# A change to a kernel

A Trainium2 kernel in Tile. Each change is traced through the code before it is run; then its result is given, and at the end why.

## The inputs

From the reference program:

~~~python
D_MODEL = 1024
BATCH = 1
SEQ = 1024
DEPTH = 1
CTX_LEN = 256
GRID_W = 64
D_MIX = 1024
HEAD_DIM = 64
N_Q_HEADS = 8
N_KV_HEADS = 2
Q_PER_KV = N_Q_HEADS // N_KV_HEADS
D_ATTN = N_Q_HEADS * HEAD_DIM
D_KV = N_KV_HEADS * HEAD_DIM
N_GM_GROUPS = 8
GM_GROUP_DIM = 64
D_GM = N_GM_GROUPS * GM_GROUP_DIM
CHUNK = 128
Q_BLOCK = 128
D_IN = D_ATTN + 2 * D_KV + 2 * D_GM
ROPE_THETA = 10000.0
N_EXPERTS = 16
CAPACITY_FACTOR = 2
EXPERT_FF = 2048
EPS = 1e-6
kernel_name = "hybrid_gqa_gmlp_ecmoe_dit_layer"
_drawn_inputs = setup_inputs
def setup_inputs(seed: int = 0) -> dict:
    key = jax.random.key(seed)
    ks = jax.random.split(key, 21)
    f32 = jnp.float32
    L = DEPTH
    def nrm(k, shape, s):
        return jax.random.normal(k, shape, f32) * s
    return {
        "x": nrm(ks[0], (BATCH, SEQ, D_MODEL), 1.0),
        "c": nrm(ks[1], (BATCH, D_MODEL), 1.0),
        "ctx": nrm(ks[2], (BATCH, CTX_LEN, D_MODEL), 1.0),
        "c_ctx": nrm(ks[3], (D_MODEL,), 1.0),
        "w_mod": nrm(ks[4], (L, D_MODEL, 6 * D_MODEL), D_MODEL ** -0.5),
        "b_mod": nrm(ks[5], (L, 6 * D_MODEL), 0.02),
        "g_mix": 1.0 + nrm(ks[6], (L, D_MODEL), 0.02),
        "g_ffn": 1.0 + nrm(ks[7], (L, D_MODEL), 0.02),
        "w_in": nrm(ks[8], (L, D_MODEL, D_IN), D_MODEL ** -0.5),
        "q_gain": 1.0 + nrm(ks[9], (L, HEAD_DIM), 0.02),
        "k_gain": 1.0 + nrm(ks[10], (L, HEAD_DIM), 0.02),
        "v_gain": 1.0 + nrm(ks[11], (L, D_GM), 0.02),
        "w_s": nrm(ks[12], (L, N_GM_GROUPS, CHUNK, CHUNK), CHUNK ** -0.5),
        "b_s": 1.0 + nrm(ks[13], (L, N_GM_GROUPS, CHUNK), 0.02),
        "w_out": nrm(ks[14], (L, D_MIX, D_MODEL), D_MIX ** -0.5),
        "w_router": nrm(ks[15], (L, D_MODEL, N_EXPERTS), D_MODEL ** -0.5),
        "w1": nrm(ks[16], (L, N_EXPERTS, D_MODEL, EXPERT_FF), D_MODEL ** -0.5),
        "w3": nrm(ks[17], (L, N_EXPERTS, D_MODEL, EXPERT_FF), D_MODEL ** -0.5),
        "w2": nrm(ks[18], (L, N_EXPERTS, EXPERT_FF, D_MODEL), EXPERT_FF ** -0.5),
        "g_final": 1.0 + nrm(ks[19], (D_MODEL,), 0.02),
    }
def setup_inputs(seed=0):
    import zlib
    import numpy as np
    out = dict(_drawn_inputs(seed))
    spreads = {}
    factors = {'ctx': 4.481,
     'g_mix': 2.947,
     'g_ffn': 2.778,
     'q_gain': 8.0,
     'k_gain': 8.0,
     'v_gain': 4.111,
     'b_s': 3.405,
     'g_final': 2.832}
    for name, (base, spread) in spreads.items():
        noise = np.random.default_rng([zlib.crc32(name.encode()), seed]).standard_normal(out[name].shape)
        drawn = base * np.exp(spread * noise) if base else spread * noise
        out[name] = __import__('jax').numpy.asarray(drawn.astype(out[name].dtype))
    for name, factor in factors.items():
        out[name] = (out[name] * factor).astype(out[name].dtype)
    return out
~~~

## The kernel

This version passes the check below. Parts that the changes do not touch are left out, as marked.

~~~python
from contextlib import ExitStack
from itertools import chain, cycle
import concourse.bass as bass
import concourse.tile as tile
from concourse import mybir
from concourse._compat import with_exitstack
F32 = mybir.dt.float32
F32R = mybir.dt.float32r
BF = mybir.dt.bfloat16
I32 = mybir.dt.int32
AF = mybir.ActivationFunctionType
OP = mybir.AluOpType
AX = mybir.AxisListType
PSUM = bass.MemoryType.PSUM
P = 128
D = 1024
S = 1024
CTX = 256
NT = S // P
NC = CTX // P
NK = NT + NC
DJ = D // P
HD = 64
NQ = 8
NKV = 2
QPK = NQ // NKV
NE = 16
CAP = 128
# ... lines 29 to 37 left out
def layer(ctx: ExitStack, tc: tile.TileContext, a, out, dbg=None):
    nc = tc.nc
    dbg = dbg or {}
    def pool(name, bufs=1, side=None, **kw):
        return tc.alloc_tile_pool(name=name, bufs=bufs, side=side, reuse_waits="tile", **kw)
# ... lines 43 to 45 left out
    rawp = pool("rawp", 2, side="right")
    whl = pool("whl", 6, side="right")
    def w_pair():
        return [[whl.tile([P, 2, 512], F32R, name=n) for n in ("whi", "wlo")] for _ in range(2)]
    def w_part(pair, jj):
        return [w[:, jj % 2, :] for w in pair[jj // 2]]
    ident = consts.tile([P, P], F32, name="ident")
    nc.gpsimd.memset(ident, 1.0)
    nc.gpsimd.affine_select(out=ident, in_=ident, compare_op=OP.is_equal, fill=0.0, base=0,
                            pattern=[[-1, P]], channel_multiplier=1)
    sel4 = consts.tile([4, 2], F32, name="sel4")
    nc.vector.tensor_add(sel4, ident[:4, 0:2], ident[:4, 2:4])
# ... lines 58 to 62 left out
    def rsqrt_mean(dst, ss, n, w):
        nc.vector.tensor_scalar(dst, ss, 1.0 / n, EPS, op0=OP.mult, op1=OP.add)
        nc.gpsimd.tensor_tensor(dst, dst, mhalf[:, :w], op=OP.pow)
# ... lines 66 to 70 left out
    modl = consts.tile([P, 32], F32, name="modl")
    B1, B2 = modc[:, 0:8, :], modl[:, 8:16]
    G1 = consts.tile([P, DJ, 2], F32, name="G1")
    G2 = consts.tile([P, DJ], F32, name="G2")
    wr = consts.tile([P, DJ, NE], F32, name="wr")
    brow = consts.tile([P, NE], F32, name="brow")
    affs32 = consts.tile([P, NT + 1, NE], F32, name="affs")
    affs = affs32[:, :NT]
    nc.gpsimd.memset(affs32[:, NT:], 0.0)
    gate = consts.tile([P, NE], F32, name="gate")
    idx = consts.tile([P, NE], I32, name="idx")
    mixp = pool("mixp")
    HA = [mixp.tile([P, 2, DJ, P], F32R, name=f"H{i}") for i in range(2)]
    gms = pool("gms")
    def gm_tiles(dt):
        return [gms.tile([P, 2048], dt, name=f"gm{i}") for i in range(2)]
    kvp = pool("kvp")
# ... lines 88 to 94 stand in the diff
        return [kvp.tile([P, 4, DJ, P], dt, name=n) for n in ("HL1", "HH1")]
    def h_part(w, t):
        return (HA[t // 2][:, t % 2] if t < 4 else HH1[:, t - 4]) if w == 0 else HL[t // 4][:, t % 4]
    psA = pool("psA", 1, space=PSUM)
    xs = pool("xs", 1, side="right")
    mS = tc.manual_schedule()
    mS.__enter__()
    vecs = xs.tile([NV, P], F32, name="vecs")
    nc.scalar.activation(csil[:, 0, 0:1], onec, AF.Silu)
    for r0, n, src in ((0, 8, "c"), (8, 8, "c_ctx")):
        nc.sync.dma_start(vecs[r0:r0 + n], a[src].rearrange("(r p) -> r p", p=P))
    pv = psA.tile([P, 512], F32, name="tp", bufs=3)
    nc.tensor.transpose(pv[:, :16], vecs[:16], ident[:16, :16])
    nc.scalar.activation(csil.rearrange("p j i -> p i j"), pv[:, :16].rearrange("p (i j) -> p i j", i=2), AF.Silu)
    nc.vector.tensor_copy(c4[:, :, 0:2], csil)
    nc.vector.tensor_sub(c4[:, :, 2:4], csil, c4[:, :, 0:2].bitcast(F32))
    def split_to(hi, lo, src, eng=None):
        nc.scalar.copy(hi, src)
        (eng or nc.vector).tensor_tensor(lo, src, hi.bitcast(F32), op=OP.subtract)
    XS = {}
    gm4 = gm_tiles(F32)
    def x_load(kt):
        XS[kt] = gm4[kt // 2 - 2][:, kt % 2 * D:(kt % 2 + 1) * D] if 4 <= kt < 8 else xs.tile(
            [P, D], F32, name="x", bufs=4)
        nc.sync.dma_start(XS[kt], a["x"][kt * P:(kt + 1) * P, :] if kt < NT else
                          a["ctx"][(kt - NT) * P:(kt - NT + 1) * P, :])
    def x_prep(kt):
        x = XS[kt]
# ... lines 123 to 126 left out
        yield
        nc.vector.tensor_scalar(x, x, r, None, op0=OP.mult)
        yield
    def x_steps(kts):
        gs = [x_prep(kt) for kt in kts]
        next(gs[0])
        for g, g2 in zip(gs, gs[1:] + [iter(())]):
            next(g2, None)
            yield
            next(g)
            yield
    LOW_P = ((2, 4, 6), (), ())
    def modulate(g, n, j):
        i = 1 if g == 2 else 0
        pt = psA.tile([P, 512], F32, name="tp", bufs=3)[:, :n * P]
        for t in range(n):
            nc.tensor.transpose(pt[:, t * P:(t + 1) * P], XS[g * 4 + t][:, j * P:(j + 1) * P], ident)
        h = xs.tile([P, 512], F32, name="h", bufs=2)[:, :n * P]
        pv, hv = (w.rearrange("p (t c) -> p t c", t=n) for w in (pt, h))
        parts = [(slice(0, 2), HA[0]), (slice(2, 4), HA[1])] if g == 0 else [(slice(0, n), HH1 if g == 1 else HHC[0])]
        nc.scalar.activation(h, pt, AF.Identity, scale=G1[:, j, i:i + 1], bias=B1[:, j, i:i + 1])
        for t, hi in parts:
            nc.vector.tensor_copy(hi[:, :, j, :], hv[:, t])
        for t, hi in parts:
            (nc.gpsimd if j in LOW_P[g] else nc.vector).tensor_tensor(HL[g][:, t, j, :], hv[:, t], hi[:, :, j, :].bitcast(F32),
                                                                      op=OP.subtract)
    def kv_group(g, side, steps):
        n = 2 if g == 2 else 4
        ps = [psA.tile([P, 512], F32, name="pj", bufs=4) for _ in range(n)]
        if g == 0:
            modulate(g, n, 0)
            modulate(g, n, 1)
            split_to(*wkv2, rkv[:, 2:4, :])
        for j in range(DJ):
# ... lines 161 to 168 left out
            for t in range(n):
                hh = (HHC[0][:, t] if g == 2 else h_part(0, g * 4 + t))[:, j, :]
                hl = HL[g][:, t, j, :]
                nc.tensor.matmul(ps[t][:, :256], hh, wkv[j // 4][0][:, j % 4, :], start=(j == 0), stop=False)
                nc.tensor.matmul(ps[t][:, :256], hh, wkv[j // 4][1][:, j % 4, :], start=False, stop=False)
                nc.tensor.matmul(ps[t][:, :256], hl, wkv[j // 4][0][:, j % 4, :], start=False, stop=(j == DJ - 1))
            for _ in range(steps[j]):
                next(side, None)
        for t in range(n):
            kt = g * 4 + t
            nc.scalar.copy(kraw[:, kt], ps[t][:, :128].rearrange("p (g d) -> p g d", g=NKV))
            nc.scalar.copy(V[:, kt * NKV:(kt + 1) * NKV], ps[t][:, 128:256].rearrange("p (g d) -> p g d", g=NKV))
    pm1 = psA.tile([P, 512], F32, name="pk", bufs=1)[:, :32].rearrange("p (b i) -> p b i", i=2)
    wraw = [rawp.tile([P, 4, 512], F32, name="raw") for _ in range(2)]
# ... lines 183 to 185 left out
    wraw += [rawp.tile([P, 4, 512], F32, name="raw") for _ in range(2)]
# ... lines 187 to 189 left out
    def mod_rows(n):
        jh = n % 2
        if jh == 0:
            XS["pr"] = psA.tile([P, 512], F32, name="pj", bufs=4)
        pr = XS["pr"]
        pair = w_pair()
        if n < 7:
            for h in range(2):
                split_to(*pair[h], wraw[n][:, h * 2:h * 2 + 2, :])
        for jj in range(4):
            j = jh * 4 + jj
            wh, wl = w_part(pair, jj)
            if n == 7:
                split_to(wh, wl, wraw[n][:, jj, :])
            nc.tensor.matmul(pr[:4, :], c4[:, j, :], wh, start=(j == 0), stop=False)
            nc.tensor.matmul(pr[:4, :], c4[:, j, :], wl, start=False, stop=(j == DJ - 1))
    def mod_columns(n, pr):
        mr = xs.tile([P, 512], F32, name="h", bufs=2)[:4]
        nc.vector.tensor_copy(mr, pr[:4, :])
# ... lines 209 to 216 left out
    for kt in range(4):
        x_load(kt)
    pr = None
    for n in range(8):
        mod_rows(n)
        if n == 2:
            pv = psA.tile([P, 512], F32, name="tp", bufs=3)
            nc.tensor.transpose(pv[:, :NV], vecs, ident[:NV, :NV])
            nc.vector.tensor_copy(colv, pv[:, :NV])
            gmixc, gffnc, bmodc, bsc, gfc = (colv[:, i:j] for i, j in ((16, 24), (24, 32), (32, 80), (80, 88), (88, 96)))
        if n % 2 == 0 and n:
            mod_columns(n // 2 - 1, pr)
        pr = XS["pr"]
        if n == 3:
# ... lines 231 to 234 left out
            for kt in range(4, 8):
                x_load(kt)
    wkv = w_pair()
    xst = x_steps(range(4))
    next(xst)
    mod_columns(3, pr)
    for _ in range(2):
# ... lines 242 to 245 left out
    for _ in xst:
# ... lines 247 to 249 left out
    wraw = [rawp.tile([P, 4, 512], F32, name="raw") for _ in range(2)]
# ... lines 251 to 266 left out
    for kt in (8, 9):
# ... lines 268 to 270 left out
    HHC = []
# ... lines 272 to 286 left out
    def at(s, k, f, *args):
        plan.setdefault((s, k), []).append((f, args))
    wst = [wb, [None, None], [None, None]]
    wrest = rawp.tile([P, 4, 512], F32, name="raw")
# ... lines 291 to 299 left out
        for jj in range(4):
# ... lines 301 to 304 left out
    wg = rawp.tile([P, 4, 512], F32, name="raw")
    gs = {}
    def g_load(n):
        if n < 64:
            cb, j = divmod(n, DJ)
            nc.sync.dma_start(wg[:, n % 4, :], a["w_mod"][j * P:(j + 1) * P, 2048 + cb * 512:2560 + cb * 512])
    def g_unit(n):
        cb, j = divmod(n, DJ)
# ... lines 313 to 320 left out
        if j == 2 and cb:
            gs["pm"] = psA.tile([P, 512], F32, name="pk", bufs=1)
            for b_ in range(4):
                nc.tensor.matmul(gs["pm"][:, b_:b_ + 1], gs[cb - 1][:, b_ * P:(b_ + 1) * P], onec, start=True, stop=True)
        if j == 4 and cb:
            c = (cb - 1) * 4
            nc.vector.tensor_tensor(modl[:, c:c + 4], gs["pm"][:, :4], bmodc[:, 16 + c:20 + c], op=OP.add)
# ... lines 328 to 338 left out
    def k_norm(step):
        kv = kraw.rearrange("p t g d -> p (t g) d")
        if step == 0:
            ks["big"] = pq_.tile([P, NK, NKV, HD], F32, name="big")
            ks["ss"] = pq_.tile([P, NK * NKV], F32, name="kss")
            nc.scalar.activation(ks["big"], kraw, AF.Square)
        big, ss = ks["big"], ks["ss"]
        if step == 1:
            nc.vector.tensor_reduce(out=ss, in_=big.rearrange("p t g d -> p (t g) d"), axis=AX.X, op=OP.add)
            rsqrt_mean(ss, ss, HD, NK * NKV)
        if step == 2:
            nc.vector.tensor_tensor(kv, kv, ss.unsqueeze(2).to_broadcast([P, NK * NKV, HD]), op=OP.mult)
        if step == 3:
            nc.vector.tensor_tensor(kv, kv, kgb[:, None, :].to_broadcast([P, NK * NKV, HD]), op=OP.mult)
        if step == 4:
            ks["kr"] = pq_.tile([P, NT, NKV * 2, 32], F32, name="kr")
        tk = big.rearrange("p t g d -> p (t g d)")[:, :NT * 128].rearrange("p (t g s i) -> p t g s i", t=NT, g=NKV, s=2)
        xk = kraw[:, :NT].rearrange("p t g (s i) -> p t g s i", s=2)
        sb = sinT.unsqueeze(2).to_broadcast([P, NT, NKV, 32])
        if step == 4:
            nc.vector.tensor_tensor(ks["kr"], kraw[:, :NT].rearrange("p t g (s i) -> p t (g s) i", s=2),
                                    cosT.unsqueeze(2).to_broadcast([P, NT, NKV * 2, 32]), op=OP.mult)
# ... lines 361 to 367 left out
    def k_pair(t2, step):
        if step == 0:
            kd = ks["kd"] = pq_.tile([P, 2, NKV, 2, HD], F32, name="vp")
            for s_ in range(2):
                kt = t2 * 2 + s_
                src = ks["kr"][:, kt].rearrange("p (g s) i -> p g (s i)", g=NKV) if kt < NT else kraw[:, kt]
                nc.vector.tensor_copy(kd[:, s_], src.unsqueeze(2).to_broadcast([P, NKV, 2, HD]))
        if step == 1:
            pk = psA.tile([P, 512], F32, name="tp", bufs=3)
            ks["pk"] = pk.rearrange("p (g t) -> p g t", g=NKV)
            for s_ in range(2):
                for g in range(NKV):
                    nc.tensor.transpose(pk[:, (g * 2 + s_) * P:(g * 2 + s_ + 1) * P],
                                        ks["kd"][:, s_, g].rearrange("p a d -> p (a d)"), ident)
        kc = K1[:, :, t2 * 2 * P:(t2 + 1) * 2 * P]
        if step == 2:
            nc.scalar.copy(kc, ks["pk"])
        if step == 3:
            nc.vector.tensor_sub(kc[HD:], ks["pk"][HD:], kc[HD:].bitcast(F32))
    for step in range(7):
        at(1 + step, 5, k_norm, step)
    for t2 in range(NK // 2):
        for step in range(4):
            at(9 + t2, 1 + step * 2, k_pair, t2, step)
    def ws_transposed():
        for h in range(2):
            pw = psA.tile([P, 512], F32, name="tp", bufs=3)
            for g in range(4):
                nc.tensor.transpose(pw[:, g * P:(g + 1) * P], wsr[:, h * 4 + g, :], ident)
            nc.scalar.copy(wsT[:, h * 4:h * 4 + 4, :], pw.rearrange("p (g i) -> p g i", g=4))
    at(0, 7, ws_transposed)
    ps = {}
    vst = {}
    def v_norm(t):
        vg = vst[t] = pq_.tile([P, 512], F32, name="vv", bufs=2)
        nc.scalar.activation(vg, ps[t], AF.Gelu)
# ... lines 404 to 412 left out
    def v_mix(t, hf):
        pm = vst["pm", hf] = psA.tile([P, 512], F32, name="tp", bufs=3).rearrange("p (g s d) -> p g s d", g=4, s=2)
        for gg in range(4):
            nc.tensor.matmul(pm[:, gg], wsT[:, hf * 4 + gg, :], vst["vp"][:, hf * 4 + gg], start=True, stop=True)
    def v_bias(t, hf):
        for s_ in range(2):
            nc.vector.tensor_tensor(
                gmall[t + s_].rearrange("p (g d) -> p g d", g=8)[:, hf * 4:hf * 4 + 4, :], vst["pm", hf][:, :, s_, :],
                bsc[:, hf * 4:hf * 4 + 4].unsqueeze(2).to_broadcast([P, 4, 64]), op=OP.add)
# ... lines 422 to 430 left out
    def u_gate(s):
        u = pq_.tile([P, 512], F32, name="vv", bufs=2)
        nc.scalar.activation(u, ps[s], AF.Gelu)
# ... lines 434 to 436 left out
    qall = []
    def q_tables():
        g = qgb[:, None].to_broadcast([P, NT, 2, 32])
        nc.gpsimd.tensor_tensor(cosG, cosT.unsqueeze(2).to_broadcast([P, NT, 2, 32]), g, op=OP.mult)
        nc.gpsimd.tensor_tensor(sinG, sinT.unsqueeze(2).to_broadcast([P, NT, 2, 32]), g, op=OP.mult)
    at(14, 7, q_tables)
    qst = {}
    def q_norm(t):
        if t == 0:
            qst["tmp"] = pq_.tile([P, NK, NKV, HD], F32, name="big").rearrange("p t g d -> p (t g d)")
        sq = qst["tmp"][:, :512]
        nc.scalar.activation(sq, ps[2 * NT + t], AF.Square)
        ss = qst["ss", t] = kvp.tile([P, NQ], F32, name="ss", bufs=2)
        nc.vector.tensor_reduce(out=ss, in_=sq.rearrange("p (h d) -> p h d", h=NQ), axis=AX.X, op=OP.add)
        rsqrt_mean(ss, ss, HD, NQ)
    def q_gain(t):
# ... lines 453 to 459 stand in the diff
            for h in range(NQ):
                nc.scalar.activation(qn[:, h], ps[2 * NT + t][:, h * HD:(h + 1) * HD], AF.Copy,
                                     scale=qst["ss", t][:, h:h + 1])
        else:
            nc.vector.tensor_tensor(qn, ps[2 * NT + t].rearrange("p (h d) -> p h d", h=NQ),
                                    qst["ss", t].unsqueeze(2).to_broadcast([P, NQ, HD]), op=OP.mult)
    def q_rotate(t):
        qn = qst[t]
        xv = qn.rearrange("p h (s i) -> p h s i", s=2)
        if t % 4 == 0:
# ... lines 470 to 489 stand in the diff
    at(10, 0, small_loads)
    hflat = [w.rearrange("p t j c -> p (t j c)") for w in (HL[0], HL[1], HH1)]
    K2 = hflat[0][:, :2560].rearrange("p (g k) -> p g k", g=NKV)
    QAB = [[hflat[0][:, 2560:3072], hflat[0][:, 3072:3584]], [hflat[0][:, 3584:], hflat[1][:, 3584:]]]
    VH, VL = (hflat[i][:, :(1 + 2 * NK * NKV) * HD] for i in (1, 2))
    def k_second(g):
        nc.scalar.copy(K2[:HD, g], K1[:HD, g])
    def k_ones():
        nc.gpsimd.memset(K2[HD:].bitcast(F32), 1.0 / HD)
    def exp_table():
        nc.scalar.activation(junk, onec, AF.Exp)
    def v_ones():
        for w, val in ((VH, 1.0), (VL, 0.0)):
            w = w.rearrange("p (b d) -> p b d", d=HD)
            nc.gpsimd.memset(w[:, ::2, :].bitcast(F32), val)
    def v_split():
        hi, lo = (w.rearrange("p (b d) -> p b d", d=HD)[:, 1::2, :] for w in (VH, VL))
        split_to(hi, lo, V)
    at(17, 1, exp_table)
    at(20, 1, k_ones)
    at(20, 2, k_second, 0)
    at(21, 2, k_second, 1)
    at(23, 7, v_ones)
    at(24, 3, v_split)
    HORD = (0, 2, 1, 3)
    U = {}
# ... lines 516 to 563 stand in the diff
    for sk in ((18, 6), (19, 2), (19, 3), (19, 4), (19, 5), (20, 0)) + tuple(
            (s, k) for s in (20, 21, 22) for k in (2, 4, 6, 7)) + ((23, 0), (23, 3), (23, 4), (23, 5), (23, 6), (23, 6)):
        at(*sk, head0, 1)
    for s in range(NS):
        n, t = divmod(s, NT)
        p = ps[s] = psA.tile([P, 512], F32, name="pj", bufs=4)
        hh, hl = h_part(0, t), h_part(1, t)
        for j in range(DJ):
            hi, lo = w_part(wst[n][j // 4], j % 4)
            nc.tensor.matmul(p, hh[:, j, :], hi, start=(j == 0), stop=False)
            nc.tensor.matmul(p, hh[:, j, :], lo, start=False, stop=False)
            nc.tensor.matmul(p, hl[:, j, :], hi, start=False, stop=(j == DJ - 1))
            for f, args in plan.pop((s, j), ()):
                f(*args)
    for sk in sorted(plan):
        for f, args in plan[sk]:
            f(*args)
    for _ in h0:
        pass
    pa.release()
    pq_.release()
    pb_ = pool("pb", 1)
    q_gain(NT - 1)
    mS.__exit__(None, None, None)
    psA.release()
    def dump(name, tl):
# ... lines 590 to 605 stand in the diff
        nc.vector.tensor_copy(brow, pr[:, :NE])
# ... lines 607 to 613 stand in the diff
        g = u % NKV
        pst = psB.tile([P, 512], F32, name="st", bufs=2)
        nc.tensor.matmul(pst, K1[:, g, kt * P:(kt + 1) * P], QA, start=True, stop=False)
# ... lines 617 to 650 stand in the diff
        nc.sync.dma_start(raw, rows(a["w_out"], jh * 512, 512, cb * 512, 512))
        if later is None:
            pair = w_pair()
# ... lines 654 to 660 stand in the diff
        else:
            later.append(raw)
# ... lines 663 to 672 stand in the diff
            CT["x", t] = CP["p"].tile([P, D], F32, name="xr", bufs=3)
            nc.sync.dma_start(CT["x", t], a["x"][t * P:(t + 1) * P, :])
        if step == 1:
            m = (raw5 if t else rawp).tile([P, 2, DJ, P], F32R, name="raw")
# ... lines 677 to 683 stand in the diff
        if step == 3:
            nc.scalar.copy(mh[:, 4:, :], CT["g"].rearrange("p (j t) -> p j t", j=4))
# ... lines 686 to 713 stand in the diff
    gtp = pool("gtp", side="right")
    raw2 = pool("raw2", 3, side="right")
    raw4 = pool("raw4", 2, side="right")
    raw5 = pool("raw5", 2)
    rt = pool("rt", side="right")
    pe_ = pool("pe", 1, side="right")
    psC = pool("psC", 1, space=PSUM)
    pc_ = pool("pc", 1, side="right")
    w4 = [raw4.tile([P, 4, 512], F32R, name="raw") for _ in range(2)]
    wob[1][1] = [[w[:, h * 2:h * 2 + 2, :] for w in w4] for h in range(2)]
    upper = pc_.tile([P, P], BF, name="upper")
    nc.gpsimd.memset(upper, 1.0)
    nc.gpsimd.affine_select(out=upper, in_=upper, compare_op=OP.is_gt, fill=0.0, base=0,
                            pattern=[[1, P]], channel_multiplier=-1)
    ones_bf = pc_.tile([P, P], BF, name="ones_bf")
    nc.vector.memset(ones_bf, 1.0)
    slots = rt.tile([P, CAP], BF, name="slots")
    nc.gpsimd.iota(slots, pattern=[[1, CAP]], base=1, channel_multiplier=0, allow_small_or_imprecise_dtypes=True)
# ... lines 732 to 737 left out
    nc.vector.tensor_copy(info[:, :, :, 1], pio[:, :, None].to_broadcast([P, NT, NE]))
    def cleaners(x, n):
        d = n // 2
        while d:
# ... lines 742 to 747 left out
            yield
# ... lines 749 to 753 left out
    def sort_chunk(t, src):
# ... lines 755 to 762 left out
        for i in range(n):
# ... lines 764 to 768 left out
            yield
        if t == NT - 1:
            x = pc_.tile([NE, CAP], F32, name="bit", bufs=4)
            for q in range(4):
                (nc.scalar.copy if q == 3 else nc.vector.tensor_copy)(x[:, q * 32:(q + 1) * 32], l[q * 32:q * 32 + NE, :])
            yield
# ... lines 775 to 777 left out
            yield
            l = yield from cleaners(y, 32)
        x = pc_.tile([NE, CAP], F32, name="bit", bufs=4)
        runs(x[:, None, :], l[:, None, :h], l[:, None, CAP - 1:h - 1:-1], h)
        yield
        x = yield from cleaners(x, h)
        if 0 < t < NT - 1:
            y = pc_.tile([NE, CAP], F32, name="bit", bufs=4)
            nc.vector.tensor_tensor(y, TOP["x"], x[:, ::-1], op=OP.max)
            yield
            x = yield from cleaners(y, CAP)
        if t < NT - 1:
            y = pc_.tile([NE, CAP], F32, name="top", bufs=2)
# ... lines 791 to 793 left out
        yield
    def c_cuts(t):
        return ((0, 4), (4, 4)) if t < NT - 1 else ((0, 4), (4, 2), (6, 2))
    def c_proj(t, k, j):
        j0, n = c_cuts(t)[k]
        if j == 0:
            CT["ps", k] = psC.tile([P, 512], F32, name="pj", bufs=3)
        ps, (mh, ml) = CT["ps", k][:, :n * P], CT["m", t]
        c0 = j0 % 4 * P
        hi, lo = (w[:, c0:c0 + n * P] for w in w_part(wob[j0 // 4][j // 4], j % 4))
        nc.tensor.matmul(ps, mh[:, j, :], hi, start=(j == 0), stop=False)
        nc.tensor.matmul(ps, mh[:, j, :], lo, start=False, stop=False)
        nc.tensor.matmul(ps, ml[:, j, :], hi, start=False, stop=(j == DJ - 1))
    def c_half(t, k):
        if k == 0:
            CT["sq", t] = pc_.tile([P, 4], F32, name="sq", bufs=3)
        j0, n = c_cuts(t)[k]
        xh_ = CT["x", t][:, j0 * P:(j0 + n) * P]
        nc.vector.tensor_add(xh_, CT["ps", k][:, :n * P], xh_)
        jk = pc_.tile([P, 512], BF, name="jk", bufs=1)
        k = (0, 1, 3)[k]
        nc.scalar.activation(jk[:, :n * P], xh_, AF.Square, accum_out=CT["sq", t][:, k:k + 1])
    def c_mean(t, k):
        sq = CT["sq", t]
# ... lines 818 to 827 left out
    def c_norm(t):
        xr = CT["x", t]
        nc.sync.dma_start(acc[t * P:(t + 1) * P, :], xr)
        xn = pc_.tile([P, D], F32, name="xn", bufs=2)
        nc.scalar.mul(xn, xr, CT["sq", t][:, 2:3])
        nc.sync.dma_start(xn2d[t * P:(t + 1) * P, :], xn)
    def c_turn(t, k):
        CT["t"] = psC.tile([P, 512], F32, name="tp", bufs=2)
        j0, n = c_cuts(t)[k]
        for jj in range(n):
            nc.tensor.transpose(CT["t"][:, jj * P:(jj + 1) * P], CT["x", t][:, (j0 + jj) * P:(j0 + jj + 1) * P], ident)
    def c_copy(t, k):
        n = c_cuts(t)[k][1]
        CT["xT"] = pc_.tile([P, 4, P], F32, name="xT", bufs=2)
        nc.scalar.copy(CT["xT"][:, :n], CT["t"][:, :n * P].rearrange("p (j t) -> p j t", j=n))
    def c_logits(t, k):
        if k == 0:
            CT["pl", t] = psC.tile([P, 512], F32, name="pr", bufs=3)
        j0, n = c_cuts(t)[k]
        for jj in range(n):
            j = j0 + jj
            nc.tensor.matmul(CT["pl", t][:, :NE], CT["xT"][:, jj, :], wr[:, j, :], start=(j == 0), stop=(j == DJ - 1))
    def c_soft(t, step):
        if step == 0:
            CT["lg"] = lg = pc_.tile([P, NE], F32, name="lg", bufs=2)
            CT["st"] = st = pc_.tile([P, 4], F32, name="stt", bufs=2)
            nc.vector.scalar_tensor_tensor(lg, CT["pl", t][:, :NE], CT["sq", t][:, 2:3], brow, op0=OP.mult, op1=OP.add)
            nc.vector.tensor_reduce(out=st[:, 0:1], in_=lg, axis=AX.X, op=OP.max, negate=True)
            nc.scalar.activation(lg, lg, AF.Exp, bias=st[:, 0:1], accum_out=st[:, 1:2])
        lg, st = CT["lg"], CT["st"]
        if step == 1:
            nc.vector.reciprocal(st[:, 2:3], st[:, 1:2])
            nc.vector.tensor_scalar(affs[:, t, :], lg, st[:, 2:3], None, op0=OP.mult)
        if step > 1 and t == NT - 1:
            if step == 2:
                dst = pc_.tile([P, 32], F32, name="adl")
# ... lines 864 to 866 left out
        if step == 2:
            CT["pT"] = psC.tile([P, 512], F32, name="pr", bufs=3)
            nc.tensor.transpose(CT["pT"][:NE, :P], affs[:, t, :], ident)
        if step == 3:
            dst = pc_.tile([NE, CAP], F32, name="adst", bufs=2)
# ... lines 872 to 874 left out
        for _ in range(n):
# ... lines 876 to 878 left out
    m1, m2, m3, m4 = ((w,) for w in (("mix", "H0"), ("gm", "gm0"), ("mix", "H1"), ("gm", "gm1")))
# ... lines 880 to 901 left out
    raws, after = {}, {}
    PLACE = [ONCE.get(n) for n in range(len(BLK))]
    for n, pl in zip([n for n in range(len(BLK)) if n not in ONCE], chain(FIRST, cycle(TURN))):
# ... lines 905 to 911 left out
    after = {k: [n for p, n in after if p == k] for k, _ in after}
    early, mid, behind = ([n for n in after[None] if any(p in ps for p, _ in PLACE[n])] for ps in (
        ("raw1", "raw2", "pe"), ("mix", "gm", "raw5", "raw4"), ("pd", "raw6")))
    def load(n, gate=None):
        if n >= len(BLK):
            return
        ts = [pools[p].tile([P, 4 // len(PLACE[n]), 512], F32, name=nm) for p, nm in PLACE[n]]
# ... lines 919 to 926 left out
    pairs, freed, held = {}, [], []
# ... lines 928 to 957 left out
    for jj in range(4):
# ... lines 959 to 996 left out
        for f, args in plan.pop((NT, p_), ()):
# ... lines 998 to 1000 left out
    for n, _ in enumerate(CT["last"]):
# ... lines 1002 to 1005 left out
    def parts(dst3, src):
# ... lines 1007 to 1023 left out
    pth = psC.tile([P, 512], F32, name="pr", bufs=3)
# ... lines 1025 to 1029 left out
    pp_ = psC.tile([P, 512], F32, name="pr", bufs=3)
# ... lines 1031 to 1036 left out
    above = pc_.tile([P, 1, NE], BF, name="above")
# ... lines 1038 to 1041 left out
    for _ in range(3):
# ... lines 1043 to 1073 left out
            px = psD.tile([P, 512], F32, name="tp", bufs=2)
# ... lines 1075 to 1086 left out
    XE, G = {}, {}
# ... lines 1088 to 1096 left out
        for jj in range(4):
# ... lines 1098 to 1101 left out
        for jj in range(4):
# ... lines 1103 to 1115 left out
    def h_turn(i):
        G["ph"] = psD.tile([P, 512], F32, name="tp", bufs=2)
        for k in range(4):
            nc.tensor.transpose(G["ph"][:, k * P:(k + 1) * P], G["s"][:, k * P:(k + 1) * P], ident)
# ... lines 1120 to 1125 left out
    def y_scale(e, cb):
        if cb == 0:
            G["ye"] = pe_.tile([P, D], F32, name="ye")
        sl = slice(cb * 512, (cb + 1) * 512)
# ... lines 1130 to 1152 left out
        for hf in range(2):
            G["gfp"].append(psD.tile([P, 512], F32, name="tp", bufs=2))
            nc.scalar.copy(G["gfp"][hf], G["gf"][:, hf * 512:(hf + 1) * 512])
    def z_late(t):
# ... lines 1157 to 1161 left out
        else:
            for hf in range(2):
                sl = slice(hf * 512, (hf + 1) * 512)
# ... lines 1165 to 1180 left out
    for hf in range(2):
# ... lines 1182 to 1212 left out
        pw = psD.tile([P, 512], F32, name="tp", bufs=2)
        for _ in range(n):
            nc.tensor.matmul(pw, XE["w"][:, 0, :P], XE["w"][:, 0, :], start=True, stop=True)
    XE["w"] = pairs[0][0]
    for hf in range(2):
# ... lines 1218 to 1221 left out
    for _ in pst:
# ... lines 1223 to 1263 left out
    for h, (n, hf, i, w, part) in enumerate(HALF):
# ... lines 1265 to 1272 left out
        pr = pairs.pop(h)
# ... lines 1274 to 1277 left out
        if w == "w2":
# ... lines 1279 to 1281 left out
            hi, lo = (x.rearrange("p a b -> p (a b)") for x in pr)
            th, tl = (G[n, i - 1][:, part, :] for n in ("th", "tl"))
            fst, lst = q == 0 and part == 0, q == 3 and part == 3
            for cb in range(2):
                sl = slice(cb * 512, (cb + 1) * 512)
# ... lines 1287 to 1301 left out
        for f, args in plan.pop((i, k), ()):
# ... lines 1303 to 1306 left out
    def y_last(cb):
        sl = slice(cb * 512, (cb + 1) * 512)
        py, ar = PY[NE - 1][cb], G["ar"][:, sl]
# ... lines 1310 to 1316 left out
    for cb in range(2):
        sl = slice(cb * 512, (cb + 1) * 512)
        for part in range(4):
            hi, lo = (x.rearrange("p a b -> p (a b)") for x in last[part])
# ... lines 1321 to 1364 left out
~~~

## The check

Each version is built for the chip and then run in the instruction-level simulator with its race detector on. The run must end, and the outputs must be finite and agree with the reference within bounds. A version can fail by a data race, a semaphore race, a deadlock, NaN or inf, wrong values, a read of memory that it has not written, or a refusal by the build. The simulator fills memory that was never written with NaN and refuses most reads of bytes that still belong to an earlier tile. Tile gives a tile its slot at its first write; tiles of one tag take their slots in the order in which the code first writes them, while other ready work may be reordered; a deadlock over slots is found when the kernel is built.

## Change 1, to the kernel above

~~~diff
--- before.py
+++ after.py
@@ -88,7 +88,7 @@
     K1 = kvp.tile([P, NKV, NK * P], F32R, name="K1")
     V = kvp.tile([P, NK * NKV, HD], F32, name="V")
     cosG, sinG = (kvp.tile([P, NT, 2, 32], F32, name=n) for n in ("cosG", "sinG"))
-    QD = [kvp.tile([P, NQ, 2, HD], F32, name="qd")]
+    QD = kvp.tile([P, NQ, 2, HD], F32, name="qd")
     pa = pool("pa", 1)
     HL = [kvp.tile([P, 4, DJ, P], F32R, name="HL0")]
     def h1_tiles(dt):
@@ -453,7 +453,7 @@
         if t < NT - 1:
             qn = pq_.tile([P, NQ, HD], F32, name="vv", bufs=2)
         else:
-            qn = pb_.tile([P, 512], F32, name="pf", bufs=4).rearrange("p (h d) -> p h d", h=NQ)
+            qn = pb_.tile([P, 512], F32, name="qn").rearrange("p (h d) -> p h d", h=NQ)
             qst["tmp"] = None
         qst[t] = qn
         if 3 <= t < NT - 1:
@@ -470,20 +470,23 @@
             w = mixp.tile([P, 2048], F32, name=f"H{t // 4}")
             qall.extend(w[:, i * 512:(i + 1) * 512] for i in range(4))
         dv = qall[t].rearrange("p (h s i) -> p h s i", h=NQ, s=2)
-        ts = qst["tmp"][:, 512:1024] if t < NT - 1 else pb_.tile([P, 512], F32, name="pf", bufs=4)
+        ts = qst["tmp"][:, 512:1024] if t < NT - 1 else pb_.tile([P, 512], F32, name="qt")
         tv = ts.rearrange("p (h s i) -> p h s i", h=NQ, s=2)
         nc.vector.tensor_tensor(dv, xv, cosG[:, t, None].to_broadcast([P, NQ, 2, 32]), op=OP.mult)
+        yield
         for i in range(2):
             nc.vector.tensor_tensor(tv[:, :, i, :], xv[:, :, 1 - i, :],
                                     sinG[:, t, None, 1 - i].to_broadcast([P, NQ, 32]), op=OP.mult)
+        yield
         nc.vector.tensor_sub(dv[:, :, 0, :], dv[:, :, 0, :], tv[:, :, 0, :])
         nc.vector.tensor_add(dv[:, :, 1, :], dv[:, :, 1, :], tv[:, :, 1, :])
+        yield
     for t in range(NT):
         s = 2 * NT + t
         at(s + 1, 0, q_norm, t)
         if t < NT - 1:
             at(s + 1, 4, q_gain, t)
-            at(*((s + 1, 7) if t == NT - 2 else (s + 2, 1)), q_rotate, t)
+            at(*((s + 1, 7) if t == NT - 2 else (s + 2, 1)), lambda t: list(q_rotate(t)), t)
     def small_loads():
         nc.sync.dma_start(qgb.rearrange("p s i -> p (s i)"), bcast(a["q_gain"], HD))
         nc.sync.dma_start(wr, a["w_router"].rearrange("(j p) e -> p j e", p=P))
@@ -516,48 +519,65 @@
     def head(u, psum, tags):
         ptile = lambda k: psum.tile([P, 512], F32, name=tags[k][0], bufs=tags[k][1])
         t, g = divmod(u, NKV)
-        if g == 0:
-            qd = QD[0]
-            nc.vector.tensor_copy(qd, qall[t].rearrange("p (h d) -> p h d", h=NQ).unsqueeze(2).to_broadcast(
-                [P, NQ, 2, HD]))
+        QA, QB = QAB[0][u % 2], QAB[1][u % 2]
+        st = {}
+        def double():
+            if g == 0:
+                nc.scalar.copy(QD, qall[t].rearrange("p (h d) -> p h d", h=NQ).unsqueeze(2).to_broadcast([P, NQ, 2, HD]))
+        def turn(s):
+            if s == 0:
+                st["pq"] = ptile(0)
+            nc.tensor.transpose(st["pq"][:, s * P:(s + 1) * P], QD[:, g * QPK + HORD[s]].rearrange("p a d -> p (a d)"),
+                                ident)
+        def high():
+            nc.scalar.copy(QA, st["pq"])
+        def low():
+            nc.vector.tensor_sub(QB[:HD], st["pq"][:HD], QA[:HD].bitcast(F32))
+            st["mx"] = kvp.tile([P, QPK, 3], F32, name="mx", bufs=2)
+        def most(n):
+            pm, mx = ptile(1), st["mx"]
+            hp, k = divmod(n, 5)
+            if k < 4:
+                h, pp = hp * 2 + k // 2, k % 2
+                nc.tensor.matmul(pm, QA[:, h * P:(h + 1) * P], K1[:, g, pp * 512:(pp + 1) * 512], start=True, stop=True)
+                nc.vector.tensor_reduce(out=mx[:, h, pp:pp + 1], in_=pm, axis=AX.X, op=OP.max)
+            else:
+                for hh_ in range(2):
+                    h = hp * 2 + hh_
+                    nc.tensor.matmul(pm[:, hh_ * 256:(hh_ + 1) * 256], QA[:, h * P:(h + 1) * P], K1[:, g, 1024:1280],
+                                     start=True, stop=True)
+                nc.vector.tensor_reduce(out=mx[:, hp * 2:hp * 2 + 2, 2:3].rearrange("p h o -> p (h o)"),
+                                        in_=pm.rearrange("p (h k) -> p h k", h=2), axis=AX.X, op=OP.max)
+        def top():
+            st["m4"] = kvp.tile([P, QPK], F32, name="m4", bufs=2)
+            nc.vector.tensor_reduce(out=st["m4"], in_=st["mx"], axis=AX.X, op=OP.max, negate=True)
+        def spread(h):
+            if h == 0:
+                st["pm"] = ptile(0)
+            nc.tensor.transpose(st["pm"][:, h * P:(h + 1) * P], st["m4"][:, h:h + 1].to_broadcast([P, P]), ident)
+        def done():
+            nc.scalar.copy(QB[HD:], st["pm"][HD:])
+            U[u] = (QA, QB)
+        return dict(double=double, turn=turn, high=high, low=low, most=most, top=top, spread=spread, done=done)
+    def in_order(f):
+        f["double"]()
+        yield
+        for s in range(QPK):
+            f["turn"](s)
             yield
-        qd = QD[0]
-        pq = ptile(0)
-        for s, h in enumerate(HORD):
-            nc.tensor.transpose(pq[:, s * P:(s + 1) * P], qd[:, g * QPK + h].rearrange("p a d -> p (a d)"), ident)
+        f["high"]()
+        f["low"]()
+        yield
+        for n in range(10):
+            f["most"](n)
             yield
-        QA, QB = QAB[0][u % 2], QAB[1][u % 2]
-        nc.scalar.copy(QA, pq)
-        nc.vector.tensor_sub(QB[:HD], pq[:HD], QA[:HD].bitcast(F32))
-        yield
-        mx = kvp.tile([P, QPK, 3], F32, name="mx", bufs=2)
-        for hp in range(2):
-            for hh_ in range(2):
-                h = hp * 2 + hh_
-                for pp in range(2):
-                    pa_ = ptile(1)
-                    nc.tensor.matmul(pa_, QA[:, h * P:(h + 1) * P], K1[:, g, pp * 512:(pp + 1) * 512], start=True,
-                                     stop=True)
-                    nc.vector.tensor_reduce(out=mx[:, h, pp:pp + 1], in_=pa_, axis=AX.X, op=OP.max)
-                    yield
-            pc = ptile(1)
-            for hh_ in range(2):
-                h = hp * 2 + hh_
-                nc.tensor.matmul(pc[:, hh_ * 256:(hh_ + 1) * 256], QA[:, h * P:(h + 1) * P], K1[:, g, 1024:1280],
-                                 start=True, stop=True)
-                yield
-            nc.vector.tensor_reduce(out=mx[:, hp * 2:hp * 2 + 2, 2:3].rearrange("p h o -> p (h o)"),
-                                    in_=pc.rearrange("p (h k) -> p h k", h=2), axis=AX.X, op=OP.max)
-        m4 = kvp.tile([P, QPK], F32, name="m4", bufs=2)
-        nc.vector.tensor_reduce(out=m4, in_=mx, axis=AX.X, op=OP.max, negate=True)
-        yield
-        pmx = ptile(0)
+        f["top"]()
+        yield
         for h in range(QPK):
-            nc.tensor.transpose(pmx[:, h * P:(h + 1) * P], m4[:, h:h + 1].to_broadcast([P, P]), ident)
+            f["spread"](h)
             yield
-        nc.scalar.copy(QB[HD:], pmx[HD:])
-        U[u] = (QA, QB)
-    h0 = head(0, psA, (("tp", 3), ("tp", 3)))
+        f["done"]()
+    h0 = in_order(head(0, psA, (("tp", 3), ("tp", 3))))
     def head0(n):
         for _ in range(n):
             next(h0, None)
@@ -590,16 +610,18 @@
         if name in dbg:
             nc.gpsimd.dma_start(dbg[name], tl)
     psB = pool("psB", 1, space=PSUM)
+    mB = tc.manual_schedule()
+    mB.__enter__()
     gt1b = pb_.tile([P, D], F32, name="gt1b")
-    def row_form(psum, dst, cols, hf):
-        pb = psum.tile([P, 512], F32, name="tp", bufs=2)
+    def row_form(psum, dst, cols, hf, bufs=2):
+        pb = psum.tile([P, 512], F32, name="tp", bufs=bufs)
         for jj in range(4):
             j = hf * 4 + jj
             nc.tensor.transpose(pb[:, jj * P:(jj + 1) * P], cols[:, j:j + 1].to_broadcast([P, P]), ident)
         nc.scalar.copy(dst[:, hf * 512:(hf + 1) * 512], pb)
     def gates():
         nc.vector.scalar_tensor_tensor(G2, modl[:, 16:24], 1.0, gffnc, op0=OP.add, op1=OP.mult)
-        pr = psB.tile([P, 512], F32, name="tp", bufs=2)
+        pr = psB.tile([P, 512], F32, name="tp", bufs=1)
         for j in range(DJ):
             nc.tensor.matmul(pr[:, :NE], B2[:, j:j + 1].to_broadcast([P, P]), wr[:, j, :], start=(j == 0),
                              stop=(j == DJ - 1))
@@ -607,7 +629,7 @@
         nc.vector.tensor_tensor(wr, wr, G2.unsqueeze(2).to_broadcast([P, DJ, NE]), op=OP.mult)
         yield
         for hf in range(2):
-            row_form(psB, gt1b, modl[:, 0:8], hf)
+            row_form(psB, gt1b, modl[:, 0:8], hf, 1)
             yield
     def scores(u, kt):
         QA, QB = U[u]
@@ -617,34 +639,40 @@
         nc.tensor.matmul(pst, K2[:, g, kt * P:(kt + 1) * P], QB, start=False, stop=True)
         pf = pb_.tile([P, 512], F32, name="pf", bufs=4)
         nc.scalar.activation(pf, pst, AF.Exp, scale=HD ** -0.5)
-        ph = pb_.tile([P, 512], F32R, name="ph", bufs=LAG + 1)
-        if kt in PH_ACT or (u == 0 and kt == 0):
+        return pf
+    def halves(kt, pf):
+        ph = pb_.tile([P, 512], F32R, name="ph", bufs=LAG)
+        if kt not in PH_DVE:
             nc.scalar.copy(ph, pf)
         else:
             nc.vector.tensor_copy(ph, pf)
-        pl = pb_.tile([P, 512], F32R, name="pl", bufs=LAG + 1)
-        (nc.vector if kt in PL_DVE else nc.gpsimd).tensor_tensor(pl, pf, ph.bitcast(F32), op=OP.subtract)
+        pl = pb_.tile([P, 512], F32R, name="pl", bufs=LAG)
+        nc.gpsimd.tensor_tensor(pl, pf, ph.bitcast(F32), op=OP.subtract)
         return ph, pl
-    def values(u, k, ph, pl):
+    def values(u, k, ph, pl, o):
         t, g = divmod(u, NKV)
-        if k == 0:
+        if k == 0 and o == 0:
             U["po", u] = psB.tile([P, 512], F32, name="po", bufs=2)
-        po = U["po", u]
         b = (k * NKV + g) * 2 * HD
-        for o, blk in enumerate((slice(b + HD, b + 3 * HD), slice(b, b + 2 * HD))):
-            sl = slice(o * 256, (o + 1) * 256)
-            for n, (st, mv) in enumerate(((VH, ph), (VL, ph), (VH, pl))):
-                nc.tensor.matmul(po[:, sl], st[:, blk], mv[:, sl], start=(k == 0 and o == 0 and n == 0),
-                                 stop=(k == NK - 1 and n == 2), skip_group_check=True)
-        if k == NK - 1:
-            del U["po", u], U[u]
-            rec = pb_.tile([P, 256], F32, name="rec", bufs=1)
-            nc.scalar.copy(rec[:HD], po[HD:, 0:256])
-            nc.scalar.copy(rec[HD:], po[:HD, 256:512])
-            U["rec"] = nc.vector.reciprocal(rec, rec)
-            dst = qall[t][:, g * 256:(g + 1) * 256]
-            nc.vector.tensor_mul(dst[:HD], po[:HD, 0:256], rec[:HD])
-            nc.vector.tensor_mul(dst[HD:], po[HD:, 256:512], rec[HD:])
+        blk = slice(b, b + 2 * HD) if o else slice(b + HD, b + 3 * HD)
+        sl = slice(o * 256, (o + 1) * 256)
+        for n, (st, mv) in enumerate(((VH, ph), (VL, ph), (VH, pl))):
+            nc.tensor.matmul(U["po", u][:, sl], st[:, blk], mv[:, sl], start=(k == 0 and o == 0 and n == 0),
+                             stop=(k == NK - 1 and n == 2), skip_group_check=True)
+    def divide(u):
+        t, g = divmod(u, NKV)
+        po = U.pop(("po", u))
+        del U[u]
+        rec = pb_.tile([P, 256], F32, name="rec", bufs=1)
+        nc.scalar.copy(rec[:HD], po[HD:, 0:256])
+        nc.scalar.copy(rec[HD:], po[:HD, 256:512])
+        yield
+        nc.vector.reciprocal(rec, rec)
+        yield
+        dst = qall[t][:, g * 256:(g + 1) * 256]
+        nc.vector.tensor_mul(dst[:HD], po[:HD, 0:256], rec[:HD])
+        nc.vector.tensor_mul(dst[HD:], po[HD:, 256:512], rec[HD:])
+        yield
     wob = [[None, None], [None, None]]
     def w_out(cb, jh, later=None):
         raw = rawp.tile([P, 4, 512], F32, name="raw")
@@ -654,7 +682,10 @@
         for jj in range(4):
             nc.vector.tensor_tensor(raw[:, jj, :], raw[:, jj, :], gt1b[:, cb * 512:(cb + 1) * 512], op=OP.mult)
             if later is None:
-                split_to(*w_part(pair, jj), raw[:, jj, :])
+                hi, lo = w_part(pair, jj)
+                nc.scalar.copy(hi, raw[:, jj, :])
+                yield
+                nc.vector.tensor_sub(lo, raw[:, jj, :], hi.bitcast(F32))
             yield
         if later is None:
             wob[cb][jh] = pair
@@ -663,10 +694,9 @@
     wlast = []
     NU = NT * NKV
     LAG = 5
-    PL_DVE, PH_ACT = (), (0, 2, 4, 5, 6, 8)
+    PH_DVE = (7, 8, 9)
     parts = {}
-    nxt = iter(())
-    side = chain(gates(), w_out(0, 0), w_out(0, 1), w_out(1, 0), w_out(1, 1, wlast))
+    side = chain(q_rotate(NT - 1), gates(), w_out(0, 0), w_out(0, 1), w_out(1, 0), w_out(1, 1, wlast))
     CT, CP = {}, {"ps": psB}
     def c_load(t, step):
         if step == 0:
@@ -677,7 +707,7 @@
             mh, ml = CT["m", t] = m[:, 0], m[:, 1]
             split_to(mh[:, :4, :], ml[:, :4, :], qall[t].rearrange("p (j t) -> p j t", j=4), nc.gpsimd)
         if step == 2:
-            CT["g"] = CP["ps"].tile([P, 512], F32, name="tp", bufs=2)
+            CT["g"] = CP["ps"].tile([P, 512], F32, name="tp", bufs=2 if t else 1)
             for jj in range(4):
                 nc.tensor.transpose(CT["g"][:, jj * P:(jj + 1) * P], gmall[t][:, jj * P:(jj + 1) * P], ident)
         mh, ml = CT["m", t] if step else (None, None)
@@ -686,28 +716,48 @@
         if step == 4:
             nc.vector.tensor_sub(ml[:, 4:, :], CT["g"].rearrange("p (j t) -> p j t", j=4), mh[:, 4:, :].bitcast(F32))
     C_AT = 12
+    HEAD = {(0, 0): (("turn", 0), ("turn", 1)), (0, 1): (("turn", 2), ("turn", 3), ("high",)), (1, 0): (("low",),),
+            (1, 1): (("most", 0),), (2, 0): (("most", 1),), (2, 1): (("most", 2),), (3, 0): (("most", 3),),
+            (3, 1): (("most", 4),), (4, 0): (("most", 5),), (5, 1): (("most", 6),), (6, 1): (("most", 7),),
+            (7, 0): (("most", 8),), (7, 1): (("most", 9), ("top",)),
+            (8, 1): (("spread", 0), ("spread", 1), ("spread", 2), ("spread", 3), ("done",))}
+    SIDE = ((0, 0), (4, 1), (9, 0))
+    fresh, fin, nxt = None, iter(()), None
+    def place(u, kt, half):
+        if kt == 9 and half == 1 and u + 2 < NU:
+            H[u + 2] = head(u + 2, psB, (("tp", 1), ("ap", 3)))
+            H[u + 2]["double"]()
+        if u and (kt, half) in SIDE:
+            next(side, None)
+        if u + 1 < NU:
+            for name, *args in HEAD.get((kt, half), ()):
+                H[u + 1][name](*args)
+    H = {1: head(1, psB, (("tp", 1), ("ap", 3)))}
     for i in range(NU * NK + LAG):
         u, kt = divmod(i, NK)
-        if i < NU * NK:
-            if kt == 0:
-                nxt = head(u + 1, psB, (("tp", 2), ("ap", 2))) if u + 1 < NU else iter(())
-            parts[i] = scores(u, kt)
-            for _ in range(3 if kt < NK - 1 else 99):
-                if next(nxt, 0) == 0:
-                    break
-        if u >= 3 and i % 6 == 0:
-            next(side, None)
-        if i == LAG + NK:
-            with tc.issue_after(U["rec"].ins):
-                q_rotate(NT - 1)
+        if fresh:
+            parts[i - 1] = halves((i - 1) % NK, fresh)
+        fresh = scores(u, kt) if i < NU * NK else None
+        place(u, kt, 0)
+        next(fin, None)
         if i >= LAG:
-            values(*divmod(i - LAG, NK), *parts.pop(i - LAG))
+            values(*divmod(i - LAG, NK), *parts[i - LAG], 0)
+        place(u, kt, 1)
+        if i >= LAG:
+            v, k = divmod(i - LAG, NK)
+            values(v, k, *parts.pop(i - LAG), 1)
+            if k == NK - 1:
+                fin = divide(v)
+                next(fin)
         if i >= NU * NK - C_AT and (i - NU * NK + C_AT) % 2 == 0 and i < NU * NK - C_AT + 8:
             c_load(0, 1 + (i - NU * NK + C_AT) // 2)
+    for _ in fin:
+        pass
     for _ in side:
         pass
     for t in range(NT):
         dump(f"o{t}", qall[t])
+    mB.__exit__(None, None, None)
     psB.release()
     pb_.release()
     kvp.release()
~~~

### Trace

1. The hunks in order.
   - `QD` changes from a list to one kvp tile, tag "qd".
   - The t=7 `q_gain` and `q_rotate` scratch moves from tag "pf" to "qn" and "qt".
   - `q_rotate` becomes a generator. Calls for t<7 are wrapped in `list`.
   - `head` returns a dict of steps, and `in_order` drives unit 0.
   - `mB` puts the attention phase under a manual schedule. In psB, "tp" goes 2→1 and "ap" 2→3.
   - `ph`/`pl` bufs go 6→5. `halves` is split out and runs one trip late.
   - `values` is split into two column halves. `divide` becomes a generator.
   - `w_out` yields after each half of the split.
   - The main loop is driven by `HEAD` and `SIDE`.

2. Space. Old pb: pf 4 + ph 6 + pl 6 = 16 tiles of 2 KiB. New pb: 4 + 5 + 5 + qn + qt = 16 tiles, so there is no growth. PSUM psB: tp 1 + st 2 + po 2 + ap 3 = 8 banks, exactly the 8 the Trainium skill's PSUM page gives per partition. All three printed "tp" users in psB (`gates`, `row_form(..., 1)`, `c_load` with t=0) ask for 1, as does `head`.

3. Unit 0 through `in_order`. It yields 1+4+1+10+1+4 = 21 times, and the 22nd call runs `done`. The plan holds 6+12+6 = 24 calls, so the last two are no-ops.
   - `double` falls at (18,6). `qall[0]` is complete at (18,1), since `list(q_rotate(0))` runs every step.
   - `high` falls at (20,0). It writes columns 2560:3072 of HL[0], which is token tile 2, last read at s=18. `low` writes 3584:4096, tile 3, last read at s=19. Both reads are earlier.
   - `most` 0 to 9 run from (20,2) to (22,4), `top` at (22,6), `done` at (23,5).
   - U[0] is set before the main loop.

4. Is QD overwritten while an odd head still needs it? `double` copies only for g==0. At (u=0, kt=9, half 1), H[2] writes QD from `qall[1]`. Head 1's `turn` steps ran at (0,0) and (0,1) of unit 0, all earlier in the code. Middle trip: unit 6 at kt 9 writes for head 8, and head 7 turned at the start of unit 6. Last: unit 12 writes for head 14 and unit 13 creates H[15] without a copy. At u=14, u+2=16 fails the guard. Tile orders the ScalarE write after the transposes' reads, so each head reads its own q.

5. Is `qall[7]` ready for head 14? `side` starts with `q_rotate(7)`, advanced at u=1 at (0,0), (4,1), (9,0), which are its three steps. Head 14's `double` comes at unit 12. Its input `qn` is written by `q_gain(7)` before `psA.release()`, and "qt" is first written by the second step before the sub and add read it.

6. The single "tp" bank: can a holder wait on a later instruction?
   - Head u+1 writes `pq` at (0,0), and its last read is `low` at (1,0). It writes `pm` at (8,1) and reads it in `done` of the same entry.
   - Side calls fall at (0,0), before the HEAD entry in `place`, then at (4,1) and (9,0). Each gates or `row_form` step writes and evacuates its bank in one call, and all three points lie outside the held intervals.
   - `c_load(0, 2)` runs at i=150, unit 15, where u+1=16 disables HEAD. Its bank is read at i=152 and i=154. The side call at i=154 precedes step 4, but by then no tp user is left: gates ends with yield 6, at unit 2.
   No slot cycle forms.

7. ph/pl with 5 buffers. At trip i, `halves` writes number i-1, which takes the slot of i-6. `values` for i-6 ran both halves at trip i-1 (i-1-5 = i-6). First wrap: i=6 writes number 5 over number 0, consumed at i=5. At trip 6 the live ones are 1 to 5, five tiles. End: i=160 writes number 159, `fresh` becomes None, and trips 160 to 164 consume 155 to 159. `parts[i-LAG]` exists each time, since number i-5 was stored at trip i-4. pf has 4 slots, and number i-4 is read by trip i-3.

8. Accumulation in `po`. The start flag sits only on k=0, o=0, n=0. By the Trainium skill's PSUM page, that clears bits for the whole bank, and later matmuls without it overwrite clear columns and add to set ones. The o=1 half, columns 256:512, first arrives with clear bits and overwrites. Between the halves, HEAD transposes and `most` go to other banks ("tp", "ap"), so their start flags cannot clear `po`. The order over k is unchanged, so the sums hold.

9. `divide`. Unit v ends at trip 10v+14. Step one copies into `rec` at that trip, the reciprocal follows at 10v+15 and the multiplies at 10v+16, through `next(fin, None)`. po of v+2 is first written at 10v+25, so two banks suffice. `del U[v]` comes after `scores` of v ended at 10v+9. The last unit ends at trip 164 and `for _ in fin` drains it. The products go to `qall[t]`, whose `double` read was earlier. `c_load(0,1)` at i=148 reads `qall[0]`, final at trip 26.

10. QA/QB alternate. Head u+1 writes parity (u+1)%2 at (0,1) and (1,0) of unit u. The previous reader, `scores` of u-1, was issued in unit u-1, and Tile adds the write-after-read wait. `done` at (8,1) writes QB's upper half and sets U[u+1] before `scores(u+1, 0)`. `mx` is full after `most` 9: `most` 0–3 and 5–8 write entries 0 and 1 of every head, and `most` 4 and 9 write entry 2 for two heads each. `top` then reads all of it.

11. The side budget and rawp. Yields: 3 + 3 + 3×8 + 4 = 34, so the 35th call appends to `wlast`. At 3 per unit from u=1, that is unit 12. rawp has 2 slots: w_out raws take A, B, A, B, and `c_load(0,1)` at unit 14 takes A, whose last reader was issued by yield 30, in unit 10. `gt1b` is complete at side call 6, before call 7 first multiplies by it.

12. Operands. `pl` is GpSimd with pf, ph, pl all in SBUF. The Trainium skill's PSUM page bars GpSimd from PSUM, and no PSUM operand reaches it here. `low` and the multiplies have one PSUM input each. `scalar.copy` into QD has a step-0 middle dimension on the source only. Cross-engine reads of one bank (`high` then `low`) are serialized by Tile.

13. The removed `issue_after` served only to hold back `q_rotate(7)`. Its data dependencies stay tracked, and its place now comes from `side`. How the builder treats a second manual section is not shown; the first, `mS`, is closed before `mB` opens.

14. Weighing: no step led to a failure. The riskiest new access is the one-bank "tp" shared by head, side and `c_load`, closed by the `SIDE` points lying outside the (0,0)–(1,0) hold and by `if u + 1 < NU`. Next comes the ph ring at `bufs=LAG`, closed by `halves` trailing `scores` by one trip. The forecast is that the run ends and the outputs agree.

Verdict before the run: it passes the check (chance of passing: 85 in 100).

### Result

The version passed the check.

## Why change 1 passed

A near version deadlocked:

~~~text
DeadlockException: Deadlock detected!
Tile raw_3977 (needed by I-3978, InstDMACopy from kernel.py::679) is waiting for a slot of tag 'raw' (without tag= or offset=, a tile's tag is its name) of pool 'rawp' (bufs=2); all of that tag's slots are held by raw_2827, raw_3443.
Tile tp_2598 (needed by I-2599, InstMatmult from kernel.py::626) is waiting for a slot of tag 'tp' (without tag= or offset=, a tile's tag is its name) of pool 'psB' (bufs=1); all of that tag's slots are held by tp_2594.
If the tiles on a line above must be live at the same time, raise bufs= for their tag or give some of them another tag.
  line 1411, in kernel: with tile.TileContext(nc) as tc:
~~~

From that version to this one:

~~~diff
--- before.py
+++ after.py
@@ -728,9 +728,9 @@
             H[u + 2] = head(u + 2, psB, (("tp", 1), ("ap", 3)))
             H[u + 2]["double"]()
+        if u and (kt, half) in SIDE:
+            next(side, None)
         if u + 1 < NU:
             for name, *args in HEAD.get((kt, half), ()):
                 H[u + 1][name](*args)
-        if u and (kt, half) in SIDE:
-            next(side, None)
     H = {1: head(1, psB, (("tp", 1), ("ap", 3)))}
     for i in range(NU * NK + LAG):
~~~

The likeliest break is the single "tp" bank of psB, shared by `head`, `gates`, `row_form` and the first `c_load`. `turn` opens `pq` at (0,0), and its last reader, `low`, comes only at (1,0); (0,0) is also a point of `SIDE`. What keeps this right is statement order inside `place`: `if u and (kt, half) in SIDE: next(side, None)` stands above the `HEAD` loop. The fourth side call, at unit 2, (0,0), is the first matmul step of `gates`; it takes the bank, copies it into `brow` and is done before head 3 opens `pq`.

The near version ran the `HEAD` loop first. Then `pq` holds the only slot with two of its four transposes written, and `gates` asks for another "tp" tile. Under `mB`, the later `turn`, `high` and `low` that would free the slot stand behind that matmul. The message fits: `tp_2598`, needed by `InstMatmult` I-2599, waits while `tp_2594` holds the tag. These are likely the `gates` tile and head 3's `pq`; the message names no kernel variables. The `raw_3977` line is likely downstream: `w_out` waits for `gt1b`, which `gates` fills. The slot rule comes from the message and the stated check; the cycle follows from the code. The build found it, so no program reached a chip.

The trace in hindsight. The forecast was right. Step 6 decided it: it put the (0,0) side call "before the HEAD entry in `place`" and gave the hold as (0,0) to (1,0), which is exactly what the near version reversed. Recounted and agreeing: 21 yields against 24 planned calls, 8 PSUM banks, 34 side yields, five live `ph`/`pl` tiles, `po` reuse at trip 10v+25. The pass settles step 13's doubt, which rested on unshown builder behaviour: a second manual section after `mS` builds. It also settles that the five-deep ring and the one-bank "tp" have no slot cycle. On a chip: not run.

To carry over. When a tag is cut to one buffer under a manual schedule, list every user's first write and last read in code order, including the order of statements within one scheduling point. Another user placed between them deadlocks when, as here, the steps that free the slot stand behind it.
